# A change to a kernel

A Trainium2 kernel in raw Bass. Each change is traced through the code before it is run; then its result is given, and at the end why.

## The inputs

From the reference program:

~~~python
D_MODEL = 1024
BATCH = 1
SEQ = 512
DEPTH = 1
D_INNER = 2 * D_MODEL
SSD_HEAD_DIM = 64
SSD_HEADS = D_INNER // SSD_HEAD_DIM
SSD_GROUPS = 4
SSD_HEADS_PER_GROUP = SSD_HEADS // SSD_GROUPS
SSD_STATE = 128
CONV_WIDTH = 4
CHUNK = 128
XBC_WIDTH = D_INNER + 2 * SSD_GROUPS * SSD_STATE
DT_MIN = 0.001
DT_MAX = 0.1
POOL_WINDOWS = (2, 4, 8, 16)
POOL_GROUPS = len(POOL_WINDOWS)
POOL_WIDTH = D_MODEL
POOL_GROUP_WIDTH = POOL_WIDTH // POOL_GROUPS
N_BRANCHES = 2
D_FF = 4 * D_MODEL
N_MOD = 6
NORM_EPS = 1e-5
IN_SPLITS = (D_INNER,
             D_INNER + XBC_WIDTH,
             D_INNER + XBC_WIDTH + SSD_HEADS,
             D_INNER + XBC_WIDTH + SSD_HEADS + POOL_WIDTH)
IN_COLS = IN_SPLITS[-1] + N_BRANCHES * D_MODEL
DEPTH_2 = 2
CHUNK_2 = 64
N_META = 16
Q_BLOCK = 128
N_A = max(1, DEPTH_2 // 2)
N_B = DEPTH_2 - N_A
N_HEADS = 8
A_HEAD_DIM = D_MODEL // N_HEADS
A_KV_HEADS = 2
IDX_HEADS = 8
IDX_DIM = 64
TOPK_MAX = 256
A_Q = N_HEADS * A_HEAD_DIM
D_FF_2 = 2816
def setup_inputs(seed=0):
    out = dict(first_inputs(seed))
    for name, value in second_inputs(seed + 1).items():
        if name != "x":
            out[name + "_2"] = value
    return out
def setup_inputs(seed=0):
    import zlib
    import numpy as np
    out = dict(_drawn_inputs(seed))
    spreads = {}
    factors = {'conv_b': 6.65,
     'qn_a_2': 8.0,
     'kn_a_2': 8.0,
     'kn_b_2': 7.225,
     'qn_b_2': 8.0,
     'lam_q1_2': 64.0,
     'lam_k1_2': 64.0,
     'lam_q2_2': 8.0,
     'lam_k2_2': 5.276,
     'conv_b_2': 5.967,
     'subln_b_2': 2.734}
    for name, (base, spread) in spreads.items():
        noise = np.random.default_rng([zlib.crc32(name.encode()), seed]).standard_normal(out[name].shape)
        drawn = base * np.exp(spread * noise) if base else spread * noise
        out[name] = __import__('jax').numpy.asarray(drawn.astype(out[name].dtype))
    for name, factor in factors.items():
        out[name] = (out[name] * factor).astype(out[name].dtype)
    return out
~~~

## The kernel

This version passes the check below. Parts that the changes do not touch are left out, as marked.

~~~python
import math
from contextlib import ExitStack
import numpy as np
import concourse.bass as bass
from concourse import mybir
ALU = mybir.AluOpType
ACT = mybir.ActivationFunctionType
AX_X = mybir.AxisListType.X
F32 = mybir.dt.float32
F32R = mybir.dt.float32r
BF16 = mybir.dt.bfloat16
P = 128
# ... lines 13 to 17 left out
TH = T // 2
# ... lines 19 to 33 left out
PAD = 16
UPW = PAD + S
QH = 8
# ... lines 37 to 39 left out
ROWL = 656
# ... lines 41 to 49 left out
PG = -(-NROWS // P)
BASE = 16512
TILE = T * 4
# ... lines 53 to 57 left out
A_CONST = A_RING + 6 * 4096
A_MISC = A_CONST + 6464
A_F = A_MISC + 7 * TILE
def const_arrays():
# ... lines 62 to 76 left out
    count = np.ones((P, 4, PAD), np.float32)
# ... lines 78 to 82 left out
        self.eng, self.sem, self.n, self.turn = eng, sem, 0, 0
# ... lines 84 to 90 left out
    def __init__(self, plan, groups, src, hi, lo, kts=(8,), cols=P, block1=True, kbase=None):
        self.U0, self.G0 = plan["U"], plan["G"]
        self.groups, self.src, self.hi, self.lo, self.kts, self.cols = groups, src, hi, lo, kts, cols
# ... lines 94 to 96 left out
        self.last = False
        plan["U"] += groups * self.upg
        plan["G"] += groups
def pair_loop(eng, link, lo, hi, body, per=0):
# ... lines 101 to 118 left out
def two_block_program(nc, I, out):
    ctx = ExitStack()
    with ctx:
        sems = {}
        def sem(name):
            if name not in sems:
                sems[name] = ctx.enter_context(nc.semaphore(name))
            return sems[name]
        def at(name, shape, dt, addr):
            return nc.alloc_sbuf_tensor_at(name, shape, dt, offset=BASE + addr)
        PS = ctx.enter_context(nc.psum_tensor("PS", [P, 8, 512], F32))
# ... lines 130 to 138 left out
        ident, tri, bdiag, ones = (mats[:, i, :] for i in range(4))
# ... lines 140 to 145 left out
        small = at("small", [P, 64], F32, A_CONST + 3072 + PG * 512 + 512)
# ... lines 147 to 150 left out
        et = [at(f"evac{i}", [P, T], F32, A_MISC + (3 + i) * TILE) for i in range(2)]
        vt = [at(f"norm_v{i}", [P, T], F32, A_MISC + (5 + i) * TILE) for i in range(2)]
        def pcol(name, i=0):
            return PC[:, bass.ds(ROWS[name] + i, 1)]
# ... lines 155 to 194 left out
        A_Q = F + 16896
        pa = at("projA", [P, 17, T], F32, A_Q)
        vtokA = at("v_tokA", [P, 5, 256], F32, A_Q + 17 * TILE)
        wtok = at("wi_tok", [P, 5, 8], F32, A_Q + 17 * TILE + 5120)
        A_T = A_Q + 17 * TILE + 5120 + 160
# ... lines 200 to 205 left out
        lt = [at(f"rstd_head{i}", [P, T], F32, A_T + (10 + i) * TILE) for i in range(2)]
# ... lines 207 to 211 left out
        pb = at("projB", [P, 16, T], F32, A_Q)
        vtokB = at("v_tokB", [P, 5, D], F32, A_Q + 16 * TILE)
        A_U = A_Q + 16 * TILE + 20480
# ... lines 215 to 219 left out
        ltB = [at(f"rstd_headB{i}", [P, T], F32, A_U + (8 + i) * TILE + 5120) for i in range(2)]
# ... lines 221 to 229 left out
        scratch = nc.dram_tensor("bias_scratch", (P, QH, ROWL), F32, kind="Internal").ap()
        plan = {"U": 0, "G": 0}
        def wsrc(w, col0, rows=P):
            v = w.rearrange("(k p) n -> p k n", p=P)
            def src(g, t, par, j, kt, cols):
# ... lines 235 to 240 left out
        def down_src(w, k0):
            v = w.rearrange("(k p) n -> p k n", p=P)
            def src(g, t, par, j, kt, cols):
                return v[:, k0 + 8 * j:k0 + 8 * j + kt, bass.ds(g * P, cols)]
            return src
        def up2_src(w):
            v = w.rearrange("(k p) n -> p k n", p=P)
            def src(g, t, par, j, kt, cols):
                return v[:, :, bass.ds(t * P + par * FF2, cols)]
            return src
        L = {}
# ... lines 252 to 274 left out
        def slot_of(l, t, par, j, ahead=0):
# ... lines 276 to 282 left out
        def acc_view(l, par, rows=P):
            a = acc_of(l, par)
            return a[0:rows, 0, :] if l.block1 else a[0:rows, :, 0:TH]
        def halves(ap):
            return ap.rearrange("p (a n) -> p a n", a=2)
        def load(sp, l):
            def body(g, t, par):
                for j, kt in enumerate(l.kts):
                    slot, fills = slot_of(l, t, par, j)
                    sp.wait_ge(sem("w_split"), unit_of(l, t, par, j) + 1)
                    sp.dma_start(wraw[slot][:, 0:kt, 0:l.cols], l.src(g, t, par, j, kt, l.cols)).then_inc(
# ... lines 294 to 309 left out
        def evac_loop(act, l, evac, after=None, link=None, per=0, first=0, between=None,
                      start=0, stop=None):
            def body(g, t, par, split=True, between=None):
                for j in range(l.upg):
                    if j == l.upg - 1:
                        act.wait_ge(sem("units_done"), unit_of(l, t, par, j) + 1)
                        evac(g, t, par)
                    if split or (par * l.upg + j) < 2 * l.upg - 2:
                        split_hi(act, l, t, par, j)
                    if between and j == l.upg - 1:
                        between(g)
                    if j == l.upg - 1 and after:
                        after(g, t, par)
            n = l.groups - (2 if l.last else 0) if stop is None else stop
            for g in range(first):
                body(g, g // 2, g % 2, between=between)
            pair_loop(act, link, max(first, start), n, body, per)
            if l.last and stop is None:
                for par in range(2):
                    body(n + par, n // 2, par, False)
        def post_loop(dve, l, post=None, link=None, per=0, after=None, first=0, between=None,
                      start=0, stop=None):
            def body(g, t, par, split=True):
                for j in range(l.upg):
                    if j == l.upg - 1 and post:
                        post(g, t, par)
                    if split or (par * l.upg + j) < 2 * l.upg - 2:
                        split_lo(dve, l, t, par, j)
                    if j == l.upg - 1 and after:
                        after(g, t, par)
            n = l.groups - (2 if l.last else 0) if stop is None else stop
            for g in range(first):
                body(g, g // 2, g % 2)
                between(g)
            pair_loop(dve, link, max(first, start), n, body, per)
            if l.last and stop is None:
                for par in range(2):
                    body(n + par, n // 2, par, False)
        def evacuated(eng, l, t, par):
            eng.wait_ge(sem("evacuated"), t * 2 + (l.G0 + par + 3))
        def products_of(pe, l, t, par, ready=None):
            pe.wait_ge(sem("evacuated"), t * 2 + (l.G0 + par + 1))
# ... lines 352 to 368 left out
        def products(pe, l, ready, first=2, between=None):
            if ready:
                if isinstance(ready, str):
                    ready = ("norm_ready", KD * NORM[ready[:2]][1]) if ready[:2] in NORM else (ready, 0)
            first = l.groups if l.kbase else min(first, l.groups)
            for g in range(first):
                products_of(pe, l, g // 2, g % 2, ready if g < 2 or l.kbase else None)
                if between:
                    between(g)
            if l.groups > first:
                pair_loop(pe, None, first, l.groups, lambda g, t, par: products_of(pe, l, t, par))
        def tile_of(buf, g):
            return buf[:, bass.ds(g, 1), :].rearrange("p o n -> p (o n)")
        NORM = {"n0": (0, 0), "n1": (1, 1), "n2": (2, None), "n3": (3, 2), "n4": (4, 3), "n5": (5, 4),
                "n6": (None, 5), "n7": (6, 6)}
        def norm_sum(pe, name, c0, count):
            pe.wait_ge(sem("sumsq_ready"), count)
            if c0:
                pe.matmul(bank(6), ones, sacc[:, META:T], start=True, stop=True).then_inc(sem("norm_sum"), 1)
# ... lines 388 to 391 left out
        def norm_root(act, name, c0, eps):
            act.wait_ge(sem("norm_sum"), NORM[name][0] + 1)
            src = bank(6) if c0 else PS[:, 6:8, 0:TH]
            dst = rs[:, META:T] if c0 else halves(rs[:, :])
            act.activation(dst, src, ACT.Sqrt, scale=1.0 / D, bias=eps_col(eps)).then_inc(sem("norm_std"), 1)
        def eps_col(eps):
            return small[:, 0:1] if eps == EPS1 else small[:, 1:2]
        def norm_hi(act, name, c0, hi):
            r0 = KD * NORM[name][1]
            for k in range(KD):
                act.wait_ge(sem("norm_v"), r0 + k + 1)
                act.activation(hi[:, k, c0:T], vt[k % 2][:, c0:T], ACT.Copy).then_inc(sem("norm_hi"), 1)
        def norm_rows(dve, link, name, c0, a, b, hi, lo, own):
            r0 = KD * NORM[name][1]
            if own:
                dve.wait_ge(sem("norm_std"), NORM[name][0] + 1)
                link(dve.reciprocal(rs[:, c0:T], rs[:, c0:T]))
            def value(k):
# ... lines 410 to 412 left out
                else:
                    link(dve.scalar_tensor_tensor(vt[k % 2][:, c0:T], R[:, k, c0:T], a(k), rs[:, c0:T], ALU.mult,
                                                  ALU.mult))
                    dve.tensor_scalar(vt[k % 2][:, c0:T], vt[k % 2][:, c0:T], b(k), None, ALU.add).then_inc(
# ... lines 417 to 432 left out
        SCALED, _done = {}, 0
# ... lines 434 to 436 left out
        def gained_hi(act, name, gain, hi, arrived):
            for k in range(KD):
                act.wait_ge(sem(arrived[0]), arrived[1] + k)
                act.activation(hi[:, k, :], R[:, k, :], ACT.Copy, scale=gain(k)).then_inc(sem("norm_hi"), 1)
# ... lines 441 to 444 left out
        def late_root(act, name):
            def between(g):
                if g == 1:
                    norm_root(act, name, 0, EPS2)
            return between
        def late_rstd(dve, name):
            def between(g):
                if g == 1:
                    dve.wait_ge(sem("norm_std"), NORM[name][0] + 1)
                    dve.reciprocal(rs[:, :], rs[:, :]).then_inc(sem("rstd"), 1)
            return between
        def late_sum(pe, name, count):
            def between(g):
                if g == 1:
                    norm_sum(pe, name, 0, count)
            return between
        def scale_loop(pool, name, norm, tile):
            pool.wait_ge(sem("rstd"), RSTD[norm])
            def body(g, t, par):
                evacuated(pool, L[name], t, par)
                apart(pool)
                x = tile(g, par)
                pool.tensor_tensor(x, x, rs[0:L[name].cols, :], ALU.mult).then_inc(sem("scaled"), 1)
            pair_loop(pool, None, 0, L[name].groups, body)
# ... lines 469 to 481 left out
        def resid_evac(act, name, l, gate=None):
            c0 = META if l.block1 else 0
            def evac(g, t, par):
# ... lines 485 to 487 left out
                act.activation(dst, acc_view(l, par), ACT.Copy, scale=scale).then_inc(sem("evacuated"), 1)
# ... lines 489 to 491 left out
        def resid_add(pool, link, name, l, stats=None):
# ... lines 493 to 497 left out
            def body(g, t, par):
                evacuated(pool, l, t, par)
                apart(pool)
                r = R[:, bass.ds(g, 1), c0:T].rearrange("p o n -> p (o n)")
                e = et[par][:, c0:T]
# ... lines 503 to 508 left out
                    pool.wait_ge(link.sem, squared)
                    pool.tensor_tensor(sacc[:, c0:T], sacc[:, c0:T], sqt[:, c0:T], ALU.add).then_inc(
                        sem("sumsq_ready"), 1)
                    pool.wait_ge(sem("sumsq_ready"), t * 2 + (stats + par + 1))
# ... lines 513 to 518 stand in the diff
            if i == 0:
                return MB[0:META, h, 400:400 + META]
            return MB[:, h, AREA[i - 1]]
        def lg_view(b, i):
            _, nq, nk, _ = TT[i]
            return PS[0:nq, b:b + 2, 0:nk // 2]
        def two(ap):
            return ap.rearrange("p (a n) -> p a n", a=2)
        def logits(pe, b, i, q, k):
            q0, nq, nk, _ = TT[i]
            for a in range(2):
                last = pe.matmul(PS[0:nq, b + a, 0:nk // 2], q[:, q0:q0 + nq], k[:, a * nk // 2:(a + 1) * nk // 2],
                                 start=True, stop=True)
            return last
        def probs_transposed(pe, i, p):
            _, nq, nk, ntile = TT[i]
            last = pe.transpose(PS[0:META, 1, 0:nq], p[0:nq, 0:META], ident[0:nq, 0:nq])
            for t in range(1, ntile):
                last = pe.transpose(PS[:, 0, (t - 1) * P:(t - 1) * P + nq], p[0:nq, META + (t - 1) * P:META + t * P],
# ... lines 538 to 553 left out
        def _(sp):
            sp.dma_start(mats[:], I["const_mats"]).then_inc(sem("mats_in"), 16)
            n = 0
            def rows(name, src):
                nonlocal n
                k, done = src.shape[0], 0
                while done < k:
                    r = ROWS[name] + done
                    m = min(k - done, P - r % P)
                    sp.dma_start(prow[r % P:r % P + m, r // P, 0:src.shape[1]], src[done:done + m, :]).then_inc(
# ... lines 564 to 573 left out
            for name, src in (("qn_b_2", I["qn_b_2"]), ("kn_b_2", I["kn_b_2"].rearrange("(o p) -> o p", o=1))):
                r = ROWS[name]
                for half in range(2):
                    sp.dma_start(prow[r % P:r % P + 1, r // P, half * 64:half * 64 + 64], src).then_inc(
# ... lines 578 to 591 left out
        def _(pool):
            link = Link(pool, sem("pool_link"))
            pool.memset(small[:, 0:1], EPS1).then_inc(sem("eps_set"), 1)
            pool.memset(small[:, 1:2], EPS2).then_inc(sem("eps_set"), 1)
# ... lines 596 to 630 left out
            for i in range(24):
# ... lines 632 to 643 left out
                if 0 <= j < 16:
                    g = j // 4
                    if j % 4 == 0:
                        pool.wait_ge(sem("ssd_yT"), 4 * g + 4)
                        pool.wait_ge(sem("evacuated"), L["z"].G0 + 4 * g + 6)
# ... lines 649 to 659 left out
            for k in range(KD):
                w = k // 2
                pool.wait_ge(sem("evacuated"), L["u"].G0 + k + 3)
# ... lines 663 to 666 left out
                src = up[:, k, :]
                for s in range(w + 1):
                    dst = et[s % 2]
                    link(pool.tensor_tensor(dst[:, PAD:UPW], src[:, PAD:UPW], src[:, PAD - 2 ** s:UPW - 2 ** s], ALU.add))
                    src = dst
                link(pool.tensor_tensor(src[:, PAD:2 * PAD], src[:, PAD:2 * PAD], inv_count[:, w, :], ALU.mult))
                link(pool.tensor_scalar(src[:, 2 * PAD:UPW], src[:, 2 * PAD:UPW], 0.5 ** (w + 1), None, ALU.mult))
                pool.tensor_tensor(up[:, k, PAD:UPW], src[:, PAD:UPW], up[:, k, PAD:UPW], ALU.subtract).then_inc(
# ... lines 675 to 677 left out
            def gate_ssd(g, t, par):
# ... lines 679 to 681 left out
                pool.tensor_tensor(z, z, et[par][:, 0:S], ALU.mult).then_inc(sem("added"), 1)
            pair_loop(pool, None, 0, KD, gate_ssd)
            def gate_pool(g, t, par):
# ... lines 685 to 689 left out
                pool.tensor_tensor(z, z, et[par][:, 0:S], ALU.add).then_inc(sem("added"), 1)
# ... lines 691 to 695 left out
            pool.wait_ge(sem("bias_rows"), QH)
# ... lines 697 to 705 left out
            def bias_back():
                src = bass.AP(scratch.tensor, P - 1, [[QH * ROWL - 1, P], [ROWL, QH], [1, T]])
                pool.dma_start(MB[:], src).then_inc(sem("bias_in"), 16)
# ... lines 709 to 713 left out
            scale_loop(pool, "pa", "n3", lambda g, par: tile_of(pa, g))
            scale_loop(pool, "kw", "n3", lambda g, par: pa[0:72, 16, :])
            pool.wait_ge(sem("scaled"), SCALED["kw"] + 1)
            pool.dma_start(kid[64:128, :], pa[0:64, 16, :]).then_inc(sem("kid_in"), 16)
            bias_mask(1)
            pool.sem_inc(sem("ms_used"), 2)
            for n, (i, h) in enumerate(combosA):
                if i == 0:
                    continue
                m = n - QH
# ... lines 724 to 726 left out
                pool.tensor_tensor(msb[m % 2][:, 0:nk], bias_of(h, i), selm[:, 0:nk], ALU.add).then_inc(sem("ms_ready"), 1)
            resid_add(pool, link, "oa", L["oa"], 32)
            scale_loop(pool, "f0u", "n4", lambda g, par: uu[par][:, 2:2 + T])
            resid_add(pool, link, "f0d", L["f0d"], 40)
# ... lines 731 to 741 stand in the diff
        @block.scalar
        def _(act):
            act.dma_start(xin[:], I["x"][0].rearrange("(t p) d -> p t d", p=P)).then_inc(sem("x_in"), 16)
            act.dma_start(metain[:], I["meta_tokens_2"]).then_inc(sem("meta_in"), 16)
            act.sem_inc(sem("evacuated"), 2)
# ... lines 747 to 750 left out
            act.activation(small[:, 8:16], PC[:, ROWS["c"]:ROWS["c"] + 8], ACT.Silu).then_inc(sem("c_ready"), 1)
# ... lines 752 to 764 left out
            def conv_in(g, t, par):
                act.wait_ge(sem("conv_done"), t * 2 + par + 1)
                act.activation(ub[par][:, 4:4 + S], acc_view(L["xbc"], par), ACT.Copy).then_inc(sem("evacuated"), 1)
            def conv_silu(g, t, par):
                act.wait_ge(sem("conv_done"), t * 2 + par + 2)
                act.activation(tile_of(xbc, g - 1), ca[1 - par][:], ACT.Silu).then_inc(sem("conv_out"), 1)
            def dt_in(g, t, par):
                act.wait_ge(sem("small_in"), 64)
                act.activation(dtT[:, 0, :], acc_view(L["dt"], par, HEADS), ACT.Identity, bias=cst[:, 0:1]).then_inc(
                    sem("evacuated"), 1)
            evac_loop(act, L["dt"], dt_in)
            act.wait_ge(sem("evacuated"), L["dt"].G0 + 3)
# ... lines 777 to 798 left out
            evac_loop(act, L["xbc"], conv_in, lambda g, t, par: (g, t, par) != (0, 0, 0) and conv_silu(g, t, par),
                      first=8, between=dt_steps, stop=8)
            evac_loop(act, L["xbc"], conv_in, conv_silu, start=8)
            conv_silu(NX, NX // 2, 0)
            for i in range(24):
# ... lines 804 to 827 left out
                act.activation(dst, acc_view(l, g % 2), f).then_inc(sem("evacuated"), 1)
# ... lines 829 to 844 left out
            evac_loop(act, L["gates"], lambda g, t, par: act.activation(
                tile_of(zT, g), acc_view(L["gates"], par), ACT.Sigmoid).then_inc(sem("evacuated"), 1))
            def branch_evac(name):
                def evac(g, t, par):
                    act.wait_ge(sem("added"), t * 2 + (ADDED[name] + par + 1))
                    act.activation(et[par][:, 0:S], acc_view(L[name], par), ACT.Copy).then_inc(sem("evacuated"), 1)
                return evac
            act.wait_ge(sem("pooled"), KD)
            evac_loop(act, L["bs"], branch_evac("bs"), lambda g, t, par: act.activation(
                tile_of(HH[:, :, META:T], g), tile_of(up[:, :, PAD:UPW], g), ACT.Copy).then_inc(sem("pooled_hi"), 1))
            act.wait_ge(sem("added"), ADDED["bs"] + KD + 2)
            for g in range(KD):
# ... lines 857 to 860 left out
                act.activation(et[g % 2][:, 0:S], acc_view(l, g % 2), ACT.Copy,
                               scale=pcol("pool_scale", g)).then_inc(sem("evacuated"), 1)
                act.wait_ge(sem("evacuated"), l.G0 + g + 3)
                act.activation(PHh[:, g, :], et[g % 2][:, 0:S], ACT.Copy).then_inc(sem("pw_hi"), 1)
                split_hi(act, l, g // 2, g % 2, 0)
            def mixed_hi(g, t, par):
                act.wait_ge(sem("added"), t * 2 + (ADDED["bp"] + par + 3))
                act.activation(tile_of(HH[:, :, META:T], g), tile_of(zT, g), ACT.Copy).then_inc(sem("mixed_hi"), 1)
# ... lines 869 to 873 left out
            for half in range(2):
                def relu(g, t, par, l=L[f"up{half}"], name=f"up{half}"):
                    act.wait_ge(sem(name + "_sq"), t * 2 + par + 1)
                    act.activation(et[par][:, 0:S], acc_view(l, par), ACT.Relu).then_inc(sem("evacuated"), 1)
                def sq_hi(g, t, par, name=f"up{half}"):
                    act.wait_ge(sem(name + "_sq"), t * 2 + par + 3)
                    act.activation(tile_of(FH, g), vt[par][:, 0:S], ACT.Copy).then_inc(sem(name + "_hi"), 1)
                evac_loop(act, L[f"up{half}"], relu, sq_hi)
                resid_evac(act, f"down{half}", L[f"down{half}"], 40)
                if half == 0:
                    act.wait_ge(sem("added"), ADDED["down0"] + KD + 2)
                    for h in range(QH):
# ... lines 886 to 889 left out
                            sem("bias_rows"), 1)
            norm_root(act, "n2", META, EPS1)
            gained_hi(act, "n3", attn_gain, HH, ("x_normed", 1))
            def copy_to(buf, l):
# ... lines 894 to 911 stand in the diff
                    act.wait_ge(sem(name + "_hn"), n - 1)
# ... lines 913 to 919 stand in the diff
            act.activation(vtokA[:, 2:4, :].rearrange("p a n -> p (a n)"), bank(1), ACT.Copy).then_inc(sem("vA"), 1)
            act.activation(vtokA[:, 4, :], bank(2)[:, 0:256], ACT.Copy).then_inc(sem("vA"), 1)
            act.activation(wtok[:, 1:5, :], bank(3)[:, 0:32].rearrange("p (t h) -> p t h", t=4), ACT.Copy,
                           scale=QH ** -0.5).then_inc(sem("vA"), 1)
            def index_relu(i):
                for h in range(QH):
                    m = (i - 1) * QH + h
# ... lines 927 to 931 left out
            def att_act(tag, n, i, h, prs, pts, mxs, maps, dst):
# ... lines 933 to 943 left out
                if 1 <= n <= len(combosA):
# ... lines 945 to 952 left out
                    act.activation(pts[k % 2][0:META, 0, 0:nq], PS[0:META, 1, 0:nq], ACT.Copy).then_inc(
                        sem(tag + "_pt"), 1)
            def outA(k):
                i, h = combosA[k]
                q0, nq, _, _ = TT[i]
                act.activation(pa[:, h, q0:q0 + nq], PS[:, 2 + k % 2, 0:nq], ACT.Copy).then_inc(sem("A_o"), 1)
# ... lines 959 to 963 left out
            for k in range(KD):
                act.wait_ge(sem("A_o"), len(combosA))
                act.activation(HH[:, k, :], pa[:, k, :], ACT.Copy).then_inc(sem("oA_hi"), 1)
            resid_evac(act, "oa", L["oa"])
            def feed_forward(x, name, before):
                gained_hi(act, name, lambda k: pcol("ln_ffn_g_2", x * KD + k), HH, added(before))
                l = L[f"f{x}u"]
                def u_in(g, t, par):
                    act.wait_ge(sem("ff_conv"), t * 2 + (2 * NF * x + par + 1))
                    act.activation(halves(uu[par][:, 2:2 + T]), acc_view(l, par), ACT.Copy).then_inc(
                        sem("evacuated"), 1)
                def gate(g, t, par):
# ... lines 976 to 978 left out
                    else:
                        act.wait_ge(sem("ff_v"), t + NF * x)
                        act.activation(tile_of(GH, t - 1), cc[1][:, :], ACT.Copy).then_inc(sem("ff_hi"), 1)
                act.wait_ge(sem("ff_pad"), 2 * x + 2)
                evac_loop(act, l, u_in, first=2, between=late_root(act, name), stop=2)
                evac_loop(act, l, u_in, gate, start=2, stop=4)
                evac_loop(act, l, u_in, gate, start=4)
                for par in range(2):
                    gate(None, NF, par)
                resid_evac(act, f"f{x}d", L[f"f{x}d"])
# ... lines 989 to 1005 stand in the diff
                i, h = combosB[k]
                q0, nq, _, _ = TT[i]
                act.activation(oT[:, h, q0:q0 + nq], PS[:, 2 + k % 2, 0:nq], ACT.Copy).then_inc(sem("B_o"), 1)
# ... lines 1009 to 1013 left out
            for h in range(QH + 2):
                if h < QH:
                    if h >= 2:
                        act.wait_ge(sem("oB_sum"), h - 1)
                    act.activation(vt[h % 2][:, :], oT[:, h, :], ACT.Square).then_inc(sem("oB_sq"), 1)
                if 1 <= h <= QH:
# ... lines 1020 to 1023 left out
                    act.activation(halves(ltB[k % 2][:, :]), PS[:, b:b + 2, 0:TH], ACT.Sqrt, scale=1.0 / P,
                                   bias=eps_col(EPS2)).then_inc(sem("oB_std"), 1)
                if h >= 2:
                    k = h - 2
                    act.wait_ge(sem("oB_v"), k + 1)
                    act.activation(HH[:, k, :], et[k % 2][:, :], ACT.Copy).then_inc(sem("oB_hi"), 1)
            resid_evac(act, "ob", L["ob"])
            feed_forward(1, "n7", "ob")
            for t in range(NT):
                b = 4 + 2 * (t % 2)
                act.wait_ge(sem("out_trans"), t + 1)
                act.activation(otok[:, t, :].rearrange("p (a n) -> p a n", a=2), PS[:, b:b + 2, :], ACT.Copy).then_inc(
                    sem("out_ready"), 1)
        @block.tensor
        def _(pe):
# ... lines 1039 to 1069 left out
            def dt_steps(g):
# ... lines 1071 to 1078 left out
                elif g == 5:
                    pe.wait_ge(sem("dt_tok"), 1)
                    pe.matmul(bank(5)[:, 0:P], tri, a_tok, start=True, stop=True)
                    pe.matmul(bank(5)[:, P:2 * P], ones, a_tok, start=True, stop=True).then_inc(sem("dt_sums"), 1)
# ... lines 1083 to 1089 left out
            for i in range(24):
# ... lines 1091 to 1136 left out
                if i >= 9 and (i - 9) % 4 == 0:
# ... lines 1138 to 1144 left out
                    pe.matmul(bank(7), ones, (sacc if gg % 2 == 0 else vt[0])[:, 0:S], start=True,
                              stop=True).then_inc(sem("gn_sum"), 1)
            products(pe, L["gates"], None)
            products(pe, L["bs"], "y_ready")
            products(pe, L["pw"], "pooled_ready")
            products(pe, L["bp"], "pw_ready")
            products(pe, L["out"], "mixed_ready")
            norm_sum(pe, "n1", META, 16)
            products(pe, L["up0"], "n1_ready")
            products(pe, L["down0"], "up0_ready")
            pe.wait_ge(sem("table_in"), 32)
            for h in range(QH):
# ... lines 1157 to 1160 left out
                pe.matmul(bank(b), lhs, oh[:, 0:512], start=True, stop=True)
                pe.matmul(bank(b + 1)[:, 0:REL - 512], lhs, oh[:, 512:REL], start=True, stop=True).then_inc(
                    sem("bias_ps"), 1)
            products(pe, L["up1"], None)
# ... lines 1165 to 1185 stand in the diff
                    pe.transpose(PS[0:n, b, c + v * P:c + (v + 1) * P], pa[:, 10 + v, t0:t0 + n], ident)
                if t:
                    last = pe.transpose(bank(3)[:, (t - 1) * 8:t * 8], pa[64:72, 16, t0:t0 + n], ident[64:72, 64:72])
            last.then_inc(sem("vA_trans"), 1)
# ... lines 1190 to 1222 left out
            def index_scores(n, i, h):
                if h == 0 and i > 0:
                    pe.wait_ge(sem("A_max"), n)
                    for hh in range(QH):
                        m = (i - 1) * QH + hh
# ... lines 1228 to 1230 left out
                        k = (kid if hh % 2 else pa[:, 16, :])[up_:up_ + 64, :]
                        logits(pe, 4 + 2 * (m % 2), i, pa[up_:up_ + 64, 12 + hh // 2, :], k).then_inc(sem("idx_ps"), 1)
                    pe.wait_ge(sem("idx_relu"), i * QH)
            attend("A", combosA, 1, lambda h, m: pa[:, h, :], lambda h, m: pa[:, 8 + h // 4, :],
                   lambda h, t: vtokA[:, t, (h // 4) * P:(h // 4 + 1) * P], lambda n: pr[n % 3], pt, index_scores)
            pe.wait_ge(sem("A_o"), len(combosA))
# ... lines 1237 to 1243 stand in the diff
                    pe.wait_ge(sem("vB"), t - 1)
                for v in range(QH):
# ... lines 1246 to 1254 stand in the diff
            attend("B", combosB, 2, lambda h, m: head_tile(h, m, 8), lambda h, m: head_tile(h, m, 0),
                   lambda h, t: vtokB[:, t, h * P:(h + 1) * P], lambda n: prB[n % 3][0], ptB, lambda n, i, h: None)
            pe.wait_ge(sem("B_max"), 2 * len(combosB))
            for h in range(QH):
# ... lines 1259 to 1261 left out
                for a in range(2):
                    last = pe.matmul(PS[:, 4 + 2 * (h % 2) + a, 0:TH], ones, vt[h % 2][:, a * TH:(a + 1) * TH],
                                     start=True, stop=True)
                last.then_inc(sem("oB_sum"), 1)
            products(pe, L["ob"], "oB_ready")
            products(pe, L["f1u"], "n7_ready", between=late_sum(pe, "n7", 56))
            products(pe, L["f1d"], ("ff_ready", NF))
# ... lines 1269 to 1277 left out
        def _(dve):
# ... lines 1279 to 1405 left out
            def pooled_lo(g, t, par):
                dve.wait_ge(sem("pooled_hi"), t * 2 + par + 1)
                dve.tensor_tensor(tile_of(HL[:, :, META:T], g), tile_of(up[:, :, PAD:UPW], g),
                                  tile_of(HH[:, :, META:T].bitcast(F32), g), ALU.subtract).then_inc(
                                      sem("pooled_ready"), 1)
            post_loop(dve, L["bs"], after=pooled_lo)
            for g in range(KD):
                dve.wait_ge(sem("pw_hi"), g + 1)
                dve.tensor_tensor(PHl[:, g, :], et[g % 2][:, 0:S], PHh[:, g, :].bitcast(F32), ALU.subtract).then_inc(
                    sem("pw_ready"), 1)
                split_lo(dve, L["pw"], g // 2, g % 2, 0)
            def mixed_lo(g, t, par):
                dve.wait_ge(sem("mixed_hi"), t * 2 + par + 1)
                dve.tensor_tensor(tile_of(HL[:, :, META:T], g), tile_of(zT, g),
                                  tile_of(HH[:, :, META:T].bitcast(F32), g), ALU.subtract).then_inc(
# ... lines 1421 to 1425 left out
            for half in range(2):
                name = f"up{half}"
                dve.sem_inc(sem(name + "_sq"), 2)
                def square(g, t, par, name=name):
                    evacuated(dve, L[name], t, par)
                    dve.tensor_tensor(vt[par][:, 0:S], et[par][:, 0:S], et[par][:, 0:S], ALU.mult).then_inc(
                        sem(name + "_sq"), 1)
                def square_lo(g, t, par, name=name):
                    dve.wait_ge(sem(name + "_hi"), t * 2 + par + 1)
                    dve.tensor_tensor(tile_of(FL, g), vt[par][:, 0:S], tile_of(FH[:].bitcast(F32), g),
                                      ALU.subtract).then_inc(sem(name + "_ready"), 1)
                post_loop(dve, L[name], square, after=square_lo)
                post_loop(dve, L[f"down{half}"])
            dve.wait_ge(sem("norm_std"), 3)
            link(dve.reciprocal(rs[:, META:T], rs[:, META:T]))
            for k in range(KD + 1):
                if k < KD:
                    dve.scalar_tensor_tensor(R[:, k, META:T], R[:, k, META:T], pcol("norm_final_w", k),
# ... lines 1444 to 1461 stand in the diff
                for h in range(QH):
                    m = (i - 1) * QH + h
                    w = wtok[:, i, h:h + 1]
                    dve.wait_ge(sem("idx_relu"), m + 1)
# ... lines 1466 to 1472 left out
                dve.wait_ge(sem("idx_sum"), i * QH)
# ... lines 1474 to 1479 left out
                if i > 1:
                    dve.wait_ge(sem("ms_ready"), (i - 1) * QH)
                dve.tensor_scalar(selm[:, 0:nk], wrk[:, 0:nk], -2e38, -BIG, ALU.is_gt, ALU.mult).then_inc(
                    sem("selected"), 1)
            def row_max(tag, n, i, m, maps, p, b, mask, free, mxs):
# ... lines 1485 to 1490 left out
                if free:
                    ins.then_inc(sem("ms_used"), 1)
                    dve.wait_ge(sem("ms_used"), n - QH + 3)
# ... lines 1494 to 1499 left out
            for n in range(len(combosA) + 1):
                if n < len(combosA):
# ... lines 1502 to 1505 left out
                    if i > 0:
                        dve.wait_ge(sem("ms_ready"), n - QH + 1)
# ... lines 1508 to 1518 left out
            for k in range(KD):
                dve.wait_ge(sem("oA_hi"), k + 1)
                dve.tensor_tensor(HL[:, k, :], pa[:, k, :], HH[:, k, :].bitcast(F32), ALU.subtract).then_inc(
                    sem("oA_ready"), 1)
            post_loop(dve, L["oa"])
            def feed_forward(x, name):
# ... lines 1525 to 1531 left out
                def conv2(g, t, par):
                    dve.wait_ge(sem("scaled"), t * 2 + (SCALED[f"f{x}u"] + par + 1))
# ... lines 1534 to 1543 left out
                def gated(t, par):
# ... lines 1545 to 1548 left out
                    else:
                        dve.wait_ge(sem("ff_hi"), t + NF * x)
                        dve.tensor_tensor(tile_of(GL, t - 1), cc[1][:, :], tile_of(GH[:].bitcast(F32), t - 1),
# ... lines 1552 to 1558 left out
                late_rstd(dve, name)(1)
                for g in range(2):
                    conv2(g, 0, g)
                post_loop(dve, l, None, link, 4, after=gated_conv2, start=2)
                for par in range(2):
                    gated(NF, par)
                post_loop(dve, L[f"f{x}d"])
            feed_forward(0, "n4")
            for k in range(KD):
# ... lines 1568 to 1576 stand in the diff
                                               ALU.mult, ALU.add, small[:, 18 + a:19 + a])
                if a:
                    ins.then_inc(sem("lam_sums"), 1)
                else:
                    link(ins)
            dve.wait_ge(sem("lam_exp"), 1)
            link(dve.tensor_tensor(small[:, 22:23], small[:, 21:22], small[:, 20:21], ALU.subtract))
            link(dve.tensor_scalar(small[:, 22:23], small[:, 22:23], -lam_init, None, ALU.add))
# ... lines 1585 to 1601 left out
            for h in range(QH + 1):
# ... lines 1603 to 1609 left out
                if h:
                    k = h - 1
                    dve.wait_ge(sem("oB_hi"), k + 1)
                    dve.tensor_tensor(HL[:, k, :], et[k % 2][:, :], HH[:, k, :].bitcast(F32), ALU.subtract).then_inc(
# ... lines 1614 to 1637 left out
~~~

## The check

Each version is built for the chip and then run in the instruction-level simulator with its race detector on. The run must end, and the outputs must be finite and agree with the reference within bounds. A version can fail by a data race, a semaphore race, a deadlock, NaN or inf, wrong values, a read of memory that it has not written, or a refusal by the build. The simulator fills memory that was never written with NaN and refuses most reads of bytes that still belong to an earlier tile.

## Change 1, to the kernel above

~~~diff
--- before.py
+++ after.py
@@ -513,6 +513,7 @@
             pair_loop(pool, link, 0, l.groups, body, 4 if stats is not None else 0)
         def tile_wait(eng, name, count):
             eng.wait_ge(sem(name), count)
+        LAG = 4
         TT = [(0, META, META, 1)] + [(META + P * j, P, META + P * (j + 1), j + 2) for j in range(NT)]
         AREA = [slice(T - P - META - P * j, T) for j in range(NT)]
         def bias_of(h, i):
@@ -731,11 +732,11 @@
             bias_back()
             scale_loop(pool, "kv", "n5", lambda g, par: tile_of(pb, g))
             bias_mask(2)
+            scale_loop(pool, "qb", "n5", lambda g, par: tile_of(pb, g + 8))
             for r, name in enumerate(("lam_q1_2", "lam_k1_2", "lam_q2_2", "lam_k2_2")):
                 if r == 0:
                     pool.wait_ge(sem("evacuated"), L["qb"].G0 + QH + 2)
                 pool.dma_start(lamr[:, r, :], I[name].to_broadcast([P, 64])).then_inc(sem("lam_in"), 16)
-            scale_loop(pool, "qb", "n5", lambda g, par: tile_of(pb, g + 8))
             resid_add(pool, link, "ob", L["ob"], 48)
             scale_loop(pool, "f1u", "n7", lambda g, par: uu[par][:, 2:2 + T])
             resid_add(pool, link, "f1d", L["f1d"])
@@ -894,18 +895,11 @@
                 return lambda g, t, par: act.activation(halves(tile_of(buf, g)), acc_view(l, par), ACT.Copy).then_inc(
                     sem("evacuated"), 1)
             act.wait_ge(sem("bias_out"), 16)
-            evac_loop(act, L["pa"], copy_to(pa, L["pa"]), first=2, between=late_root(act, "n3"))
-            evac_loop(act, L["kw"], lambda g, t, par: act.activation(
-                halves(pa[0:72, 16, :]), acc_view(L["kw"], par, 72), ACT.Copy).then_inc(sem("evacuated"), 1))
-            act.wait_ge(sem("scaled"), SCALED["kw"] + 1)
-            def head_norms(name, tiles, src, denom, lts):
-                for n, tile in enumerate(tiles):
-                    if n >= 2:
-                        act.wait_ge(sem(name + "_hs"), n - 1)
-                    act.activation(vt[n % 2][:, :], src[:, tile, :], ACT.Square).then_inc(sem(name + "_sq"), 1)
-                    if n >= 1:
-                        root(name, n - 1, denom, lts)
-                root(name, len(tiles) - 1, denom, lts)
+            def square(name, n, src, scaled):
+                act.wait_ge(sem("scaled"), scaled)
+                if n >= 2:
+                    act.wait_ge(sem(name + "_hs"), n - 1)
+                act.activation(vt[n % 2][:, :], src, ACT.Square).then_inc(sem(name + "_sq"), 1)
             def root(name, n, denom, lts):
                 act.wait_ge(sem(name + "_hs"), n + 1)
                 if n >= 2:
@@ -913,7 +907,15 @@
                 b = 4 + 2 * (n % 2)
                 act.activation(halves(lts[n % 2][:, :]), PS[:, b:b + 2, 0:TH], ACT.Sqrt, scale=1.0 / denom,
                                bias=eps_col(EPS2)).then_inc(sem(name + "_std"), 1)
-            head_norms("qkA", range(10), pa, P, lt)
+            def norms_A(g):
+                late_root(act, "n3")(g)
+                if 0 <= g - LAG < 10:
+                    square("qkA", g - LAG, pa[:, g - LAG, :], SCALED["pa"] + g - LAG + 1)
+                if 0 <= g - LAG - 2 < 10:
+                    root("qkA", g - LAG - 2, P, lt)
+            evac_loop(act, L["pa"], copy_to(pa, L["pa"]), first=16, between=norms_A)
+            evac_loop(act, L["kw"], lambda g, t, par: act.activation(
+                halves(pa[0:72, 16, :]), acc_view(L["kw"], par, 72), ACT.Copy).then_inc(sem("evacuated"), 1))
             act.wait_ge(sem("vA_trans"), 1)
             act.activation(vtokA[0:META, 0, :], bank(0)[0:META, 0:256], ACT.Copy).then_inc(sem("vA"), 1)
             act.activation(vtokA[:, 1, :], bank(0)[:, 256:512], ACT.Copy).then_inc(sem("vA"), 1)
@@ -989,17 +991,29 @@
             feed_forward(0, "n4", "oa")
             gained_hi(act, "n5", lambda k: pcol("kv_norm_g_2", k), HH, added("f0d"))
             gained_hi(act, "n6", lambda k: attn_gain(KD + k), QHh, added("f0d"))
-            evac_loop(act, L["kv"], copy_to(pb, L["kv"]), first=2, between=late_root(act, "n5"))
+            def norms_k(g):
+                late_root(act, "n5")(g)
+                if 0 <= g - LAG < 8:
+                    square("qkB", g - LAG, pb[:, g - LAG, :], SCALED["kv"] + g - LAG + 1)
+                if 0 <= g - LAG - 2 < 8:
+                    root("qkB", g - LAG - 2, 64, et)
+            evac_loop(act, L["kv"], copy_to(pb, L["kv"]), first=16, between=norms_k)
             for t in range(5):
                 rows = META if t == 0 else P
                 b = 4 + 2 * (t % 2)
                 act.wait_ge(sem("vB_trans"), t + 1)
                 act.activation(vtokB[0:rows, t, :].rearrange("p (a n) -> p a n", a=2), PS[0:rows, b:b + 2, :],
                                ACT.Copy).then_inc(sem("vB"), 1)
+            def norms_q(g):
+                if 0 <= g - 1 < 8:
+                    square("qkB", g + 7, pb[:, g + 7, :], SCALED["qb"] + g)
+                if 0 <= g - 3 < 8:
+                    root("qkB", g + 5, 64, et)
             evac_loop(act, L["qb"], lambda g, t, par: act.activation(
-                halves(tile_of(pb, g + 8)), acc_view(L["qb"], par), ACT.Copy).then_inc(sem("evacuated"), 1))
-            act.wait_ge(sem("scaled"), SCALED["qb"] + QH)
-            head_norms("qkB", range(16), pb, 64, ltB)
+                halves(tile_of(pb, g + 8)), acc_view(L["qb"], par), ACT.Copy).then_inc(sem("evacuated"), 1), first=8,
+                between=norms_q)
+            for g in range(8, 11):
+                norms_q(g)
             act.wait_ge(sem("lam_sums"), 1)
             act.activation(small[:, 20:22], small[:, 18:20], ACT.Exp).then_inc(sem("lam_exp"), 1)
             def outB(k):
@@ -1165,21 +1179,22 @@
             products(pe, L["down1"], "up1_ready")
             pe.wait_ge(sem("bias_rows"), QH)
             norm_sum(pe, "n2", META, 24)
-            products(pe, L["pa"], "n3_ready", between=late_sum(pe, "n3", 32))
+            def head_sum(name, n, mat):
+                pe.wait_ge(sem(name + "_sq"), n + 1)
+                if n >= 2:
+                    pe.wait_ge(sem(name + "_std"), n - 1)
+                b = 4 + 2 * (n % 2)
+                for a in range(2):
+                    last = pe.matmul(PS[:, b + a, 0:TH], mat, vt[n % 2][:, a * TH:(a + 1) * TH], start=True,
+                                     stop=True)
+                last.then_inc(sem(name + "_hs"), 1)
+            def sums_A(g):
+                late_sum(pe, "n3", 32)(g)
+                if 0 <= g - LAG - 1 < 10:
+                    head_sum("qkA", g - LAG - 1, ones)
+            products(pe, L["pa"], "n3_ready", 16, sums_A)
             products(pe, L["kw"], None)
-            def head_sums(name, count, mat):
-                for n in range(count):
-                    pe.wait_ge(sem(name + "_sq"), n + 1)
-                    if n >= 2:
-                        pe.wait_ge(sem(name + "_std"), n - 1)
-                    b = 4 + 2 * (n % 2)
-                    for a in range(2):
-                        last = pe.matmul(PS[:, b + a, 0:TH], mat, vt[n % 2][:, a * TH:(a + 1) * TH], start=True,
-                                         stop=True)
-                    last.then_inc(sem(name + "_hs"), 1)
             pe.wait_ge(sem("scaled"), SCALED["kw"] + 1)
-            pe.wait_ge(sem("norm_std"), 4)
-            head_sums("qkA", 10, ones)
             for t, (t0, n, _, _) in enumerate(TT):
                 b, c = t // 2, (t % 2) * 256
                 for v in range(2):
@@ -1237,7 +1252,11 @@
             products(pe, L["oa"], "oA_ready")
             products(pe, L["f0u"], "n4_ready", between=late_sum(pe, "n4", 40))
             products(pe, L["f0d"], ("ff_ready", 0))
-            products(pe, L["kv"], "n5_ready", between=late_sum(pe, "n5", 48))
+            def sums_k(g):
+                late_sum(pe, "n5", 48)(g)
+                if 0 <= g - LAG - 1 < 8:
+                    head_sum("qkB", g - LAG - 1, bdiag)
+            products(pe, L["kv"], "n5_ready", 16, sums_k)
             pe.wait_ge(sem("scaled"), SCALED["kv"] + 16)
             for t, (t0, n, _, _) in enumerate(TT):
                 if t >= 2:
@@ -1246,9 +1265,13 @@
                     last = pe.transpose(PS[0:n, 4 + 2 * (t % 2) + v // 4, (v % 4) * P:(v % 4 + 1) * P],
                                         pb[:, 8 + v, t0:t0 + n], ident)
                 last.then_inc(sem("vB_trans"), 1)
-            products(pe, L["qb"], "n6_ready")
-            pe.wait_ge(sem("vB"), 5)
-            head_sums("qkB", 16, bdiag)
+            def sums_q(g):
+                if 0 <= g - 2 < 8:
+                    pe.wait_ge(sem("vB"), 5)
+                    head_sum("qkB", g + 6, bdiag)
+            products(pe, L["qb"], "n6_ready", 8, sums_q)
+            for g in range(8, 10):
+                sums_q(g)
             pe.wait_ge(sem("qkB_hn"), 16)
             def head_tile(h, m, base):
                 return pb[64 * (h % 2):64 * (h % 2) + 64, base + 4 * m + h // 2, :]
@@ -1444,18 +1467,22 @@
                                              rs[:, META:T], ALU.mult, ALU.mult).then_inc(sem("x_normed"), 1)
                 if k:
                     gained_lo(dve, "n3", attn_gain, HH, HL, k - 1)
-            post_loop(dve, L["pa"], first=2, between=late_rstd(dve, "n3"))
-            post_loop(dve, L["kw"])
             link(dve.tensor_scalar(small[:, 2:3], pcol("qn_a_2"), P ** -0.5, None, ALU.mult))
             link(dve.tensor_scalar(small[:, 3:4], pcol("qn_b_2"), 64 ** -0.5, None, ALU.mult))
             link(dve.tensor_scalar(small[:, 4:5], pcol("subln_b_2"), 1.0 - lam_init, None, ALU.mult))
-            def head_scale(name, tiles, src, gain, lts):
-                for n, tile in enumerate(tiles):
-                    dve.wait_ge(sem(name + "_std"), n + 1)
-                    link(dve.reciprocal(lts[n % 2][:, :], lts[n % 2][:, :]))
-                    dve.scalar_tensor_tensor(src[:, tile, :], src[:, tile, :], gain(tile), lts[n % 2][:, :], ALU.mult,
-                                             ALU.mult).then_inc(sem(name + "_hn"), 1)
-            head_scale("qkA", range(10), pa, lambda t: small[:, 2:3] if t < 8 else pcol("kn_a_2"), lt)
+            def head_scale(name, n, tile, gain, lts):
+                dve.wait_ge(sem(name + "_std"), n + 1)
+                link(dve.reciprocal(lts[n % 2][:, :], lts[n % 2][:, :]))
+                dve.scalar_tensor_tensor(tile, tile, gain, lts[n % 2][:, :], ALU.mult, ALU.mult).then_inc(
+                    sem(name + "_hn"), 1)
+            def scales_A(g):
+                late_rstd(dve, "n3")(g)
+                n = g - LAG - 3
+                if 0 <= n < 10:
+                    head_scale("qkA", n, pa[:, n, :], small[:, 2:3] if n < 8 else pcol("kn_a_2"), lt)
+            post_loop(dve, L["pa"], first=16, between=scales_A)
+            scales_A(16)
+            post_loop(dve, L["kw"])
             dve.wait_ge(sem("vA"), 5)
             def select(i):
                 _, nq, nk, _ = TT[i]
@@ -1568,9 +1595,18 @@
                 gained_lo(dve, "n5", lambda k: pcol("kv_norm_g_2", k), HH, HL, k)
             for k in range(KD):
                 gained_lo(dve, "n6", lambda k: attn_gain(KD + k), QHh, QHl, k)
-            post_loop(dve, L["kv"], first=2, between=late_rstd(dve, "n5"))
-            post_loop(dve, L["qb"])
-            head_scale("qkB", range(16), pb, lambda t: small[:, 3:4] if t >= 8 else pcol("kn_b_2"), ltB)
+            def scales_k(g):
+                late_rstd(dve, "n5")(g)
+                n = g - LAG - 3
+                if 0 <= n < 8:
+                    head_scale("qkB", n, pb[:, n, :], pcol("kn_b_2"), et)
+            post_loop(dve, L["kv"], first=16, between=scales_k)
+            def scales_q(g):
+                if 0 <= g - 4 < 8:
+                    head_scale("qkB", g + 4, pb[:, g + 4, :], small[:, 3:4], et)
+            post_loop(dve, L["qb"], first=8, between=scales_q)
+            for g in range(8, 12):
+                scales_q(g)
             dve.wait_ge(sem("lam_in"), 64)
             for a in range(2):
                 ins = dve.tensor_tensor_reduce(lamr[:, 2 * a, :], lamr[:, 2 * a, :], lamr[:, 2 * a + 1, :], 1.0, 0.0,
~~~

### Trace

1. Hunks in order.
 - `LAG = 4` is added.
 - Pool: the `qb` `scale_loop` moves ahead of the four `lamr` DMAs.
 - ACT, block A: `head_norms` becomes `square` plus `root`, called from `norms_A` inside an unrolled `pa` loop (`first=16`). It touches `vt`, `lt`, banks 4-7 and `qkA_*`.
 - ACT, block B: `norms_k` and `norms_q` are added, with `et` in place of `ltB`, and `first=16` and `first=8`.
 - PE: `head_sum` is called from `sums_A`, `sums_k` and `sums_q`. The `norm_std` wait of 4 is removed, and the `vB` wait moves inside `sums_q`.
 - DVE: `head_scale` is called per tile from `scales_A/k/q`. The three `small` gains are formed before `pa`.

2. Index ranges, A. ACT squares n = g-4, so g = 4..13 gives n = 0..9. PE sums n = g-5 at g = 5..14. ACT roots n = g-6 at g = 6..15. DVE scales n = g-7 at g = 7..16, and g = 16 comes from the explicit `scales_A(16)`. All ten tiles pass every stage.

3. Index ranges, B. For keys, n = 0..7 runs at ACT 4..11, PE 5..12, ACT root 6..13 and DVE 7..14, all inside 16 groups. For queries, square n = g+7 runs at g = 1..8, sum n = g+6 at 2..9, root n = g+5 at 3..10 and scale n = g+4 at 4..11. The tails `range(8, 11)`, `range(8, 10)` and `range(8, 12)` cover these, so n = 8..15 is complete and `qkB_hn` reaches the 16 that PE awaits.

4. Can the A chain block itself? Take g = 10.
 - ACT evacuates group 10 after `units_done`, then squares tile 6 on `scaled >= SCALED["pa"]+7`. Pool scales tile 6 once group 6 is evacuated, which happened earlier on ACT.
 - Square 6 also needs `_hs >= 5`, meaning sum 4, which PE issues at its g = 9.
 - ACT root 4 needs `_hs >= 5`, the same sum, and `_hn >= 3`, which is scale 2 at DVE g = 9.
 - PE sum 5 at g = 10 needs `_sq >= 6`, square 5 at ACT g = 9, and `_std >= 4`, root 3 at ACT g = 9.
 - DVE scale 3 needs `_std >= 4`, also ACT g = 9.
 - `products_of` for group 10 asks `evacuated` for G0+11. With the two initial increments that is group 8.
 
 Every wait points at an earlier trip. Within ACT trip g, `evac` and `split_hi` precede `between`, so the splits for PE and DVE are not held behind that trip's norm.

5. The first trips: at g = 1, PE `late_sum`, ACT `late_root` and DVE `late_rstd` run as before, and square 0 comes at g = 4. Pool cannot scale until `rstd`, and DVE sets it at g = 1 without needing a head norm. No cycle there.

6. Query chain, g = 1. Square 8 waits for `SCALED["qb"]+1`, tile 0 scaled. Does Pool get there? In the old order Pool first waited for all of `qb` to be evacuated before the lambda DMAs, and ACT would now stop at g = 1. The moved `scale_loop` runs first, so tile 0 is scaled after its own evacuation. The lambda DMAs keep the wait `L["qb"].G0 + QH + 2`, and DVE reads `lamr` only after `lam_in` 64. Closed.

7. Trailing query trips: sum 15 at PE g = 9 waits `_sq` 16 from ACT g = 8 and `_std` 14 from root 13, also at ACT g = 8. Root 15 at ACT g = 10 waits `_hs` 16 and `_hn` 14, scale 13 at DVE g = 9, which needs root 13. All of these are reachable.

8. PSUM. Sums use banks 4-5 for even n and 6-7 for odd n. The first conflict candidate is `norm_root` reading banks 6-7 at g = 1 against sum 1. Did the removed `norm_std` wait carry that order? Sum 1 needs `_sq` 2, and square 1 needs `scaled`. Pool's scaling needs `rstd`, which DVE produces after waiting for `norm_std`. The order is carried transitively.

9. The accumulators share the time. `acc_of` is left out, but `late_sum` already used 6-7 between groups, and the passing code ran `qb` products while vB copies occupied 4-7, with only `vB` 5 before the sums. Those two facts put running accumulators outside 4-7.

10. vB transposes write banks 4-7 with no wait at t = 0 and 1. Has ACT read roots 6 and 7 by then? PE waits `SCALED["kv"] + 16`, which needs Pool's tile 15, hence ACT's evacuation of group 15. Root 7 was issued on ACT at g = 13, and the Trainium skill's PSUM page gives the ScalarE queue as strict FIFO. The evacuation's increment therefore follows both reads. In the other direction, sum 8 waits `vB` 5, so the copies are done.

11. Buffers. `vt[n % 2]` is rewritten by square n only after `_hs >= n-1`, sum n-2. Across the phases square 8 waits `_hs` 7, which covers sum 6 in the same buffer. `et` or `lt` is rewritten by root n only after `_hn >= n-1`. Root 8 waits scale 6.

12. `et` now holds statistics. Earlier users: `resid_evac` and `resid_add` of `f0d`. Pool finishes those adds before any `kv` scaling, and square 0 needs that scaling. Later users are the `oB` stage, where DVE writes `et` after its own scales, and `ob` and `f1d`, later still. `bias_mask(2)` runs on Pool during this time; its body is left out, so its operands cannot be read. No printed line gives `et` to it.

13. `lt` is written earlier, during `pa`. Its addresses lie 27 tiles and more above `A_Q`; ACT waits `bias_out` before `pa`, as before. Live tensors at those addresses are not fully printed. `HH`/`HL` hold the n3 input, and their placement is not printed either.

14. `pb` tiles 8..15 hold values first, then queries. ACT's `qb` evacuation follows its waits on `vB_trans` 1..5, so transposes have read the values. `square` reads `pb[:, g + 7]`, tile 8 at g = 1, query 0. DVE scales `pb[:, g + 4]`, tile 8 at g = 4. Gains: n < 8 gets `kn_b_2`, the others `small[:, 3:4]`, as before. In A, tiles 0-7 get `small[:, 2:3]` and 8-9 get `kn_a_2`.

15. The gains are linked on DVE before `pa`, so they are written and awaited before the first `head_scale`. In each scale the reciprocal is linked before its reader, which answers the VectorE page's stale read after a write on the same engine.

16. Empty loops: `pair_loop(16, 16)` resembles the existing `xbc` call with `first=8, stop=8`, which yields `pair_loop(8, 8)`. A layer with `last` set would repeat its final two groups, but `kv`, `qb` and `pa` are all followed by further layers. `products(..., 16, sums_A)` passes `ready` only for g < 2, as before.

17. Weighing: every printed wait closes. The riskiest new access is the root's write to `et` during `kv`, closed by Pool's order from `resid_add` to `scale_loop` and by `_hn`. What is left is unseen aliasing of `lt` and the body of `bias_mask`. The forecast is a pass.

Verdict before the run: it passes the check (chance of passing: 82 in 100).

### Result

The version passed the check.

## Why change 1 passed

A near version deadlocked:

~~~text
DeadlockException: Deadlock detected!
simulate(): machine quiescent with 17 timeline(s) still parked — deadlock:
  core 0 I-11681: parked on SemWait { wait: SyncWait { sync_type: semaphore, id: 206, ant_name: Some("qkB_sq"), wait_mode: sem_ge_imm, wait_value: Some(9), wait_reg: None }, receive_overhead_ns: 12 }
  core 0 I-16129: parked on SemWait { wait: SyncWait { sync_type: semaphore, id: 153, ant_name: Some("w_hi_ready"), wait_mode: sem_ge_imm, wait_value: Some(283), wait_reg: None }, receive_overhead_ns: 7 }
[cut]
~~~

From that version to this one:

~~~diff
--- before.py
+++ after.py
@@ -733,9 +733,9 @@
             scale_loop(pool, "kv", "n5", lambda g, par: tile_of(pb, g))
             bias_mask(2)
+            scale_loop(pool, "qb", "n5", lambda g, par: tile_of(pb, g + 8))
             for r, name in enumerate(("lam_q1_2", "lam_k1_2", "lam_q2_2", "lam_k2_2")):
                 if r == 0:
                     pool.wait_ge(sem("evacuated"), L["qb"].G0 + QH + 2)
                 pool.dma_start(lamr[:, r, :], I[name].to_broadcast([P, 64])).then_inc(sem("lam_in"), 16)
-            scale_loop(pool, "qb", "n5", lambda g, par: tile_of(pb, g + 8))
             resid_add(pool, link, "ob", L["ob"], 48)
             scale_loop(pool, "f1u", "n7", lambda g, par: uu[par][:, 2:2 + T])
~~~

The weakest point is the new early start of the query norms. At `g` = 1 of `qb`, ACT now runs `square("qkB", g + 7, ..., SCALED["qb"] + g)`, which waits until Pool has scaled query tile 0. Pool must therefore reach the `qb` `scale_loop` while ACT is still in its second trip. The line that secures this is `scale_loop(pool, "qb", ...)`, which the change puts ahead of the `lamr` DMAs.

The near version kept it behind them. There Pool first waits for `L["qb"].G0 + QH + 2`, that is G0+10, reached only after all eight `qb` groups are evacuated, since `evacuated` starts two ahead. ACT, parked after group 1, has reached G0+4. Each waits for the other, so square 8 never runs.

The message shows one end of this: `qkB_sq` parked at 9, which is `head_sum` for n = 8 (`n + 1`) at PE's `g` = 2. The parked `w_hi_ready` wait is likely a follow-on, because ACT also makes the high splits.

In the old order the same lambda wait was harmless, because ACT evacuated all of `qb` before waiting for any scaled query tile. The rule comes from the code: an in-order Pool queue may not wait for all evacuations before work that those evacuations need.

On a chip. No chip run of this version is shown, and a pass in the simulator leaves that open.

The trace in hindsight. The forecast was right. Step 6 decided it: it asked whether Pool reaches tile 0 and closed on the moved loop, the very move the near version lacks.

Step 4's "Every wait points at an earlier trip" is too wide. ACT's evacuation of group 10, listed there, waits on `units_done` for group 10 itself, work of PE's trip 10. No cycle follows, because PE issues those products before sum 5 of that trip.

Steps 9, 12, 13 and 16 rested on unprinted lines: `acc_of`, the body of `bias_mask`, the placement around `lt`, and where `last` is set. The pass shows the simulator met no fault from them. Step 17 ranked the `et` write above the Pool order, though the near run shows the order was the live risk.

To carry over. When per-tile waits are moved into a loop that also evacuates those tiles, check every wait standing earlier on the engine that serves them: one that asks for the whole loop's evacuations closes a cycle.
